# A change to a kernel

A Trainium2 kernel in Tile. Each change is traced through the code before it is run; then its result is given, and at the end why.

## The inputs

From the reference program:

~~~python
D_MODEL = 1024
BATCH = 1
SEQ = 2048
DEPTH = 1
D_MIX = D_MODEL
HEAD_DIM = 64
A_WIDTH = D_MIX // 4
A_BLOCKS = A_WIDTH // HEAD_DIM
A_BLOCK = HEAD_DIM
CONV_W = 4
LRU_C = 8.0
B_WIDTH = 3 * D_MIX // 8
B_HEADS = B_WIDTH // HEAD_DIM
B_DK = HEAD_DIM
B_DV = HEAD_DIM
B_FDIM = B_HEADS * B_DK
CHUNK = 64
C_WIDTH = D_MIX - A_WIDTH - B_WIDTH
C_HEADS = C_WIDTH // HEAD_DIM
C_HEAD = HEAD_DIM
C_LORA_W = 64
C_LORA_A = 64
C_LORA_G = 128
C_COLS = 3 * C_WIDTH + C_LORA_W + C_LORA_A + C_LORA_G
P_SIZES = (A_WIDTH, A_WIDTH, B_FDIM, B_FDIM, B_WIDTH, B_WIDTH, C_COLS)
P_WIDTH = 2 * A_WIDTH + 2 * B_FDIM + 2 * B_WIDTH + C_COLS
D_FF = -(-8 * D_MODEL // (3 * 256)) * 256
NORM_EPS = 1e-6
GN_EPS = 64e-5
kernel_name = 'hybrid_rglru_hgrn2_rwkv7_block'
_first_inputs = setup_inputs
_narrow_inputs = setup_inputs
~~~

The reference program's inputs, by name, type and shape:

~~~text
x: float32 [1, 2048, 1024]
c: float32 [1, 1024]
norm1_g: float32 [1, 1024]
norm2_g: float32 [1, 1024]
ada_w: float32 [1, 1024, 6144]
ada_b: float32 [1, 6144]
w_in: float32 [1, 1024, 3456]
conv_w: float32 [1, 4, 256]
conv_b: float32 [1, 256]
rg_w: float32 [1, 4, 64, 64]
rg_b: float32 [1, 256]
ig_w: float32 [1, 4, 64, 64]
ig_b: float32 [1, 256]
lru_lam: float32 [1, 256]
hgrn_lb: float32 [1, 384]
rwkv_mu: float32 [1, 1408]
rwkv_w0: float32 [1, 384]
rwkv_w_up: float32 [1, 64, 384]
rwkv_a0: float32 [1, 384]
rwkv_a_up: float32 [1, 64, 384]
rwkv_g_up: float32 [1, 128, 384]
rwkv_k_k: float32 [1, 384]
rwkv_k_a: float32 [1, 384]
rwkv_r_k: float32 [1, 6, 64]
rwkv_lnx_w: float32 [1, 384]
rwkv_lnx_b: float32 [1, 384]
mix_beta: float32 [1, 1024]
w_out: float32 [1, 1024, 1024]
ffn_w_gate: float32 [1, 1024, 2816]
ffn_w_up: float32 [1, 1024, 2816]
ffn_w_down: float32 [1, 2816, 1024]
final_g: float32 [1024]
~~~

## The kernel

This version passes the check below.

~~~python
from contextlib import contextmanager
from itertools import chain, islice, zip_longest
import numpy as np
import concourse.bass as bass
import concourse.tile as tile
from concourse import mybir
from concourse._compat import with_exitstack
F = mybir.dt.float32
R = mybir.dt.float32r
I8 = mybir.dt.int8
AF = mybir.ActivationFunctionType
OP = mybir.AluOpType
PSUM = bass.MemoryType.PSUM
T = 2048
D = 1024
FF = 2816
TB = 512
KC = D // 128
NB = T // TB
NF = FF // 128
NIN = 27
NCH = TB // 64
NG = TB // 128
EPS = 1e-6
GN_EPS = 64e-5
DEC = 0.6065306597126334
PCOLS = {}
IN_ORDER = (25, 26, 19, 16, 22, 7, 4, 10, 13, 0, 2, 20, 17, 23, 8, 5, 11, 14, 1, 3, 21, 18, 24, 9, 6, 12, 15)
def _param_cols():
    n = 0
    for name, k in (("c", 8), ("n1", 8), ("n2", 8), ("ada_b", 48), ("conv_w", 8), ("conv_b", 2), ("rg_b", 2),
                    ("ig_b", 2), ("lam", 2), ("lb", 3), ("mu", 11), ("w0", 3), ("a0", 3), ("k_k", 3), ("k_a", 3),
                    ("r_k", 3), ("lnx_w", 3), ("lnx_b", 3), ("beta", 8), ("final_g", 8)):
        PCOLS[name] = (n, n + k)
        n += k
    return n
NPAR = _param_cols()
@with_exitstack
def hybrid_kernel(ctx, tc, x, par, ada_w, w_in, rgw, igw, w_up, a_up, g_up, w_out,
                  w_gate, w_upf, w_down, cst, msk, out):
    nc = tc.nc
    V, A, G, PE, SP = nc.vector, nc.scalar, nc.gpsimd, nc.tensor, nc.sync
    cp = ctx.enter_context(tc.tile_pool(name="cp", bufs=1))
    dp = ctx.enter_context(tc.tile_pool(name="dp", bufs=1))
    mp = ctx.enter_context(tc.tile_pool(name="mp", bufs=1))
    pp = ctx.enter_context(tc.tile_pool(name="pp", bufs=1, space=PSUM))
    clock = {"feed": 0, "mix": 1000000, "dense": 2000000}
    @contextmanager
    def level(name):
        outer = tc.cur_priority
        tc.cur_priority = clock[name]
        yield
        clock[name] = tc.cur_priority
        tc.cur_priority = outer
    def act(o, i, f=AF.Copy, **k):
        return A.activation(o, i, f, **k)
    def stt(o, a, s, b, op0, op1):
        return V.scalar_tensor_tensor(o, a, s, b, op0=op0, op1=op1)
    def ts(o, a, s1, s2, op0, op1):
        return V.tensor_scalar(o, a, s1, s2, op0=op0, op1=op1)
    NBUF = {"tr": 10, "th": 8}
    def tile_of(tag, dt=F):
        return mp.tile([128, 520], dt, name=tag, bufs=NBUF[tag])
    def tr_():
        return tile_of("tr")[:, 0:TB]
    def tr65_():
        return tile_of("tr").rearrange("p (c t) -> p c t", t=65)
    def th_():
        return tile_of("th")[:, 0:TB]
    def bank(tag, bufs):
        return pp.tile([128, 512], F, name=tag, bufs=bufs)
    def pm_():
        return bank("pm", 2)
    def ph_():
        return bank("ph", 2)
    def xs_():
        return dp.tile([128, TB], F, name="xs", bufs=11)
    def parts_():
        return dp.tile([128, TB], R, name="hh", bufs=16), dp.tile([128, TB], R, name="hl", bufs=16)
    P = cp.tile([128, NPAR], F, name="P")
    SP.dma_start(P, par)
    def pc(name, i=0):
        a, b = PCOLS[name]
        assert a + i < b
        return P[:, a + i:a + i + 1]
    def pcs(name):
        a, b = PCOLS[name]
        return P[:, a:b]
    C = mp.tile([128, 384 + 520], F, name="C")
    SP.dma_start(C, cst[:, 128:])
    ident = C[:, 0:128]
    cen = C[:, 128:256]
    gmask = C[:, 256:384]
    d0 = C[:, 384:904]
    M = mp.tile([128, 6, TB // 2], I8, name="M")
    def raw_w(src):
        w = dp.tile([128, TB], F, name="wr", bufs=3)
        SP.dma_start(w[:, :src.shape[1]], src)
        return w
    for l in range(0, 6, 2):
        V.tensor_copy(M[:, l:l + 2, :].rearrange("p l t -> p (l t)"), raw_w(msk[:, l * TB // 2:l * TB // 2 + TB]))
    cs = cp.tile([128, 8], F, name="cs")
    act(cs, pcs("c"), AF.Sigmoid)
    V.tensor_mul(cs, cs, pcs("c"))
    ab = PCOLS["ada_b"][0]
    Q = cp.tile([128, 80], F, name="Q")
    A1, B1 = Q[:, 64:72], Q[:, 72:80]
    aones = cp.tile([128, 128], R, name="aones")
    V.memset(aones.bitcast(F), 1.0)
    bones = cp.tile([128, 128], R, name="bones")
    V.tensor_copy(bones, raw_w(cst[:, 0:128])[:, 0:128])
    ones = cp.tile([128, 128], F, name="ones")
    V.memset(ones, 1.0)
    epsc = cp.tile([128, 3], F, name="epsc")
    V.memset(epsc[:, 0:1], EPS)
    V.memset(epsc[:, 1:2], GN_EPS)
    V.memset(epsc[:, 2:3], 1e-12)
    eps_n, eps_g, eps_k = epsc[:, 0:1], epsc[:, 1:2], epsc[:, 2:3]
    Q2 = cp.tile([128, 32], F, name="Q2")
    omu, nkk, oka, lb, olb = Q[:, 0:11], Q[:, 11:14], Q[:, 14:17], Q[:, 17:20], Q[:, 20:23]
    sp, nsp8, sp8 = Q[:, 24:26], Q[:, 26:28], Q[:, 28:30]
    s1, s2, s3 = Q[:, 32:35], Q[:, 35:38], Q[:, 38:41]
    A2, B2, G1, G2 = Q2[:, 0:8], Q2[:, 8:16], Q2[:, 16:24], Q2[:, 24:32]
    ts(omu, pcs("mu"), -1.0, 1.0, OP.mult, OP.add)
    ts(nkk, pcs("k_k"), -1.0, None, OP.mult, OP.bypass)
    ts(oka, pcs("k_a"), -1.0, 1.0, OP.mult, OP.add)
    V.tensor_sub(s1, pcs("lb"), pcs("lb"))
    act(s1, s1, AF.Exp)
    V.reciprocal(s2, s1)
    V.tensor_mul(s1, s1, s2)
    V.tensor_sub(lb, s1, s1)
    ts(olb, lb, -1.0, 1.0, OP.mult, OP.add)
    act(s1[:, 0:2], pcs("lam"), AF.Abs)
    act(s1[:, 0:2], s1[:, 0:2], AF.Exp, scale=-1.0)
    ts(s2[:, 0:2], s1[:, 0:2], 1.0, None, OP.add, OP.bypass)
    act(s3[:, 0:2], s2[:, 0:2], AF.Ln)
    ts(s2[:, 0:2], s2[:, 0:2], -1.0, None, OP.add, OP.bypass)
    ts(sp, s2[:, 0:2], 0.0, None, OP.is_equal, OP.bypass)
    V.tensor_add(s2[:, 0:2], s2[:, 0:2], sp)
    V.tensor_add(s3[:, 0:2], s3[:, 0:2], sp)
    V.reciprocal(s2[:, 0:2], s2[:, 0:2])
    V.tensor_mul(s3[:, 0:2], s3[:, 0:2], s2[:, 0:2])
    V.tensor_mul(s3[:, 0:2], s3[:, 0:2], s1[:, 0:2])
    ts(s2[:, 0:2], pcs("lam"), -1.0, 0.0, OP.mult, OP.max)
    V.tensor_add(sp, s2[:, 0:2], s3[:, 0:2])
    ts(nsp8, sp, -8.0, None, OP.mult, OP.bypass)
    ts(sp8, sp, 8.0, None, OP.mult, OP.bypass)
    wau = mp.tile([128, 384], F, name="wau")
    SP.dma_start(wau[0:64], w_up)
    SP.dma_start(wau[64:128], a_up)
    gup = mp.tile([128, 384], F, name="gup")
    SP.dma_start(gup, g_up)
    rgt = mp.tile([128, 2, 128], F, name="rgt")
    igt = mp.tile([128, 2, 128], F, name="igt")
    for j in range(2):
        SP.dma_start(rgt[:, j, :], rgw[j])
        SP.dma_start(igt[:, j, :], igw[j])
    ADA = {0: B1, 1: A1, 2: G1, 3: B2, 4: A2, 5: G2}
    def ada_tile(w, part, half, k):
        c = part * D + half * 512
        SP.dma_start(w, ada_w[k * 128:(k + 1) * 128, c:c + 512])
    def ada_scale(part):
        if part in (1, 4):
            dst = ADA[part]
            stt(dst, dst, 1.0, pcs("n1" if part == 1 else "n2"), OP.add, OP.mult)
    def ada_pe(part, half, tile):
        h = slice(half * 4, half * 4 + 4)
        dst, o = ADA[part], ab + part * 8
        p = ph_()
        for k in range(KC):
            w = tile()
            ada_tile(w, part, half, k)
            for j in range(4):
                PE.matmul(p[:, j:j + 1], w[:, j * 128:(j + 1) * 128], cs[:, k:k + 1], start=(k == 0 and j == 0),
                          stop=False, skip_group_check=True)
            yield
        V.tensor_add(dst[:, h], p[:, 0:4], P[:, o:o + 8][:, h])
    def ada_dve(part, half, tile):
        h = slice(half * 4, half * 4 + 4)
        dst, o = ADA[part], ab + part * 8
        with level("feed"):
            acc = xs_()
        for k in range(KC):
            with level("feed"):
                w = tile()
                ada_tile(w, part, half, k)
                if k:
                    stt(acc, w, cs[:, k:k + 1], acc, OP.mult, OP.add)
                else:
                    ts(acc, w, cs[:, k:k + 1], None, OP.mult, OP.bypass)
            yield
        with level("feed"):
            p = bank("pd", 2)
            for j in range(4):
                PE.matmul(p[:, j:j + 1], acc[:, j * 128:(j + 1) * 128], ones[:, 0:1], start=(j == 0), stop=False,
                          skip_group_check=True)
            V.tensor_add(dst[:, h], p[:, 0:4], P[:, o:o + 8][:, h])
    def ada_rest():
        for part in range(2, 6):
            for half in range(2):
                yield from ada_dve(part, half, lambda: dp.tile([128, TB], F, name="wr", bufs=3))
            with level("feed"):
                ada_scale(part)
    def split(src, hi, lo):
        act(hi, src)
        G.tensor_sub(lo, src, hi.bitcast(F))
    def split_v(src, hi, lo):
        act(hi, src)
        V.tensor_sub(lo, src, hi.bitcast(F))
    def w_parts():
        return dp.tile([128, TB], R, name="wh", bufs=4), dp.tile([128, TB], R, name="wl", bufs=4)
    def load_w(src, fn):
        ws = []
        with level("feed"):
            for c in range(0, src.shape[1], TB):
                n = min(TB, src.shape[1] - c)
                w = raw_w(src[:, c:c + n])
                hi, lo = w_parts()
                fn(w[:, :n], hi[:, :n], lo[:, :n])
                ws.append((hi, lo))
        return ws
    def project(h, ws):
        p = bank("pd", 2)
        n, tot = 0, 3 * len(h)
        with level("dense"):
            for k, (hh, hl) in enumerate(h):
                wh, wl = ws[k // 4]
                c = slice((k % 4) * 128, (k % 4 + 1) * 128)
                for a, b in ((wh, hh), (wh, hl), (wl, hh)):
                    PE.matmul(p, a[:, c], b, start=(n == 0), stop=(n == tot - 1))
                    n += 1
        return p
    def blocksum(src, p, tag):
        hi = tile_of(tag, R)[:, 0:TB]
        lo = tile_of(tag, R)[:, 0:TB]
        split_v(src, hi, lo)
        PE.matmul(p, bones, hi, start=True, stop=False)
        return p, PE.matmul(p, bones, lo, start=False, stop=True)
    def order(i, j):
        tc.add_manual_dep(i.ins, j.ins.name,
                          mybir.DependencyInfo(mybir.DependencyClass.NoSync, mybir.DependencyReason.DATA),
                          reason="order")
    def rsqrt_of(r, p, scale, eps):
        p, mm = p
        table = A.preload_act_table_set("natural_log_exp_and_others")
        order(table, mm)
        order(act(r, p, AF.Ln, scale=scale, bias=eps), table)
        act(r, r, AF.Exp, scale=-0.5)
        return r
    def square_sum(s, t):
        q = xs_()
        act(q, t, AF.Square)
        if s is None:
            return q
        V.tensor_add(s, s, q)
        return s
    def rstd_of(s):
        hi, lo = w_parts()
        split_v(s, hi, lo)
        p = bank("pd", 2)
        PE.matmul(p, aones, hi, start=True, stop=False)
        mm = PE.matmul(p, aones, lo, start=False, stop=True)
        r = dp.tile([128, TB], F, name="rstd", bufs=2)
        return rsqrt_of(r, (p, mm), 1.0 / D, eps_n)
    def load_x(src, b, k):
        t = xs_()
        SP.dma_start(t, src[k, :, b * TB:(b + 1) * TB])
        return t
    def x_stats(bs, step):
        for b in bs:
            s = None
            for k in range(KC):
                with level("feed"):
                    s = square_sum(s, load_x(x, b, k))
                if k % step == step - 1:
                    yield
            with level("feed"):
                RS[b] = rstd_of(s)
    def make_h(xt, rs, gain, shift):
        hs = []
        def low(k, t, hi, lo):
            stt(lo, t, shift[:, k:k + 1], hi.bitcast(F), OP.add, OP.subtract)
            hs.append((hi, lo))
        todo = []
        for k in range(KC):
            t = xs_()
            stt(t, xt(k), gain[:, k:k + 1], rs, OP.mult, OP.mult)
            hi, lo = parts_()
            act(hi, t, AF.Identity, bias=shift[:, k:k + 1])
            todo.append((k, t, hi, lo))
            if k > 1:
                low(*todo.pop(0))
        for a in todo:
            low(*a)
        return hs
    pcar = cp.tile([128, 11], F, name="pcar")
    V.memset(pcar, 0.0)
    Hc = cp.tile([128, 3, 64], F, name="Hc")
    V.memset(Hc, 0.0)
    pd = tc.dram_tile([NIN, 128, T], F, name="pd")
    yd = tc.dram_tile([KC, 128, T], F, name="yd")
    def load_p(t, c, b):
        SP.dma_start(t, pd[c, :, b * TB:(b + 1) * TB])
        return t
    def shifted(b, i, t):
        p = tile_of("tr")
        V.tensor_copy(p[:, 7:8], pcar[:, i:i + 1])
        load_p(p[:, 8:520], 16 + i, b)
        V.tensor_copy(pcar[:, i:i + 1], p[:, 519:520])
        act(t, p[:, 8:520], AF.Copy, scale=omu[:, i:i + 1])
        stt(t, p[:, 7:519], pc("mu", i), t, OP.mult, OP.add)
        return t
    def lora(b):
        t1 = mp.tile([128, TB], F, name="l1", bufs=1)
        shifted(b, 9, t1)
        act(t1[0:64], t1[0:64], AF.Tanh)
        t2 = mp.tile([128, TB], F, name="l2", bufs=1)
        shifted(b, 10, t2)
        act(t2, t2, AF.Sigmoid)
        return t1, t2
    HD = ((slice(0, 64), slice(64, 128)), (slice(64, 128), slice(0, 64)))
    def after(i, j):
        tc.add_manual_dep(i.ins, j.ins.name,
                          mybir.DependencyInfo(mybir.DependencyClass.NoSync, mybir.DependencyReason.DATA),
                          reason="a whole-array product between two row tiles")
    def c64(t):
        return t.rearrange("p (c t) -> p c t", t=64)
    def rwkv(b, pr, lr):
        cols = slice(pr * 128, (pr + 1) * 128)
        l1, l2 = lr
        k = shifted(b, 3 + pr, tr_())
        pz = pm_()
        PE.matmul(pz, wau[0:64, cols], l1[0:64], start=True, stop=True)
        sc = tr65_()
        V.memset(sc[:, :, 0:1], 0.0)
        act(sc[:, :, 1:65], c64(pz), AF.Sigmoid, bias=pc("w0", pr))
        pz = pm_()
        PE.matmul(pz, wau[64:128, cols], l1[64:128], start=True, stop=True)
        a = tr_()
        act(a, pz, AF.Sigmoid, bias=pc("a0", pr))
        cum = tr65_()
        V.tensor_tensor_scan(cum.rearrange("p c t -> p (c t)"), d0, sc.rearrange("p c t -> p (c t)"), 0.0,
                             op0=OP.mult, op1=OP.add)
        E = tr65_()
        act(E, cum, AF.Exp, scale=-DEC)
        Ei = tr_()
        act(c64(Ei), cum[:, :, 1:65], AF.Exp, scale=DEC)
        sq = tr_()
        act(sq, k, AF.Square, scale=pc("k_k", pr))
        rn = rsqrt_of(sq, blocksum(sq, pm_(), "tr"), 1.0, eps_k)
        kap = tr_()
        stt(kap, k, nkk[:, pr:pr + 1], rn, OP.mult, OP.mult)
        KG = mp.tile([128, 2, NCH, 128], F, name="KG", bufs=1)
        BK = mp.tile([128, NCH, 128], F, name="BK", bufs=1)
        GB = mp.tile([128, NCH, 128], F, name="GB", bufs=1)
        VS = mp.tile([128, 2, NCH, 64], F, name="VS", bufs=1)
        for e in range(2):
            s, o = HD[e]
            V.tensor_mul(KG[s, e, :, 0:64], c64(kap)[s], E[s, :, 0:64])
        stt(kap, kap, -1.0, a, OP.mult, OP.mult)
        for e in range(2):
            s, o = HD[e]
            V.tensor_mul(BK[s, :, e * 64:e * 64 + 64], c64(kap)[s], c64(Ei)[s])
        ts(a, a, pc("k_a", pr), oka[:, pr:pr + 1], OP.mult, OP.add)
        V.tensor_mul(k, k, a)
        for e in range(2):
            s, o = HD[e]
            V.tensor_mul(BK[s, :, 64 - e * 64:128 - e * 64], c64(k)[s], c64(Ei)[s])
        r = shifted(b, pr, tr_())
        for e in range(2):
            s, o = HD[e]
            V.tensor_mul(KG[s, e, :, 64:128], c64(r)[s], E[s, :, 1:65])
        we = mp.tile([128, NCH], F, name="we", bufs=2)
        V.tensor_copy(we, E[:, :, 64])
        stt(r, r, pc("r_k", pr), k, OP.mult, OP.mult)
        v = shifted(b, 6 + pr, tr_())
        pb, _ = blocksum(r, pm_(), "tr")
        p = pm_()
        for g in range(NG):
            PE.matmul(p[:, g * 128:(g + 1) * 128], v[:, g * 128:(g + 1) * 128], cen, start=True, stop=True)
        p4 = p.rearrange("p (g v) -> p g v", v=128)
        for e in range(2):
            s, o = HD[e]
            for par in range(2):
                src = p4[par * 64:par * 64 + 64, :, e * 64:e * 64 + 64]
                if e:
                    V.tensor_copy(VS[o, e, par:NCH:2, :], src)
                else:
                    act(VS[o, e, par:NCH:2, :], src)
        bonus = v
        V.tensor_mul(bonus, v, pb)
        for q in range(0, NCH, 4):
            for e in range(2):
                s, o = HD[e]
                p = pm_()
                for c in range(q, q + 4):
                    PE.matmul(p[:, (c - q) * 128:(c - q + 1) * 128], BK[s, c, :], KG[s, e, c, :], start=True, stop=True)
                pv = p.rearrange("p (c t) -> p c t", t=128)
                V.tensor_mul(GB[s, q:q + 4, :], pv[s], gmask[s, None, :].to_broadcast([64, 4, 128]))
                V.tensor_mul(KG[o, e, q:q + 4, :], pv[o], gmask[o, None, :].to_broadcast([64, 4, 128]))
        for q in range(0, NCH, 4):
            p = pm_()
            for c in range(q, q + 4):
                PE.transpose(p[:, (c - q) * 128:(c - q + 1) * 128], BK[:, c, :], ident)
            act(BK[:, q:q + 4, :], p.rearrange("p (c t) -> p c t", t=128))
        nd = tc.dram_tile([128, NCH, 64], F, name=f"nd{b}_{pr}")
        SP.dma_start(nd, GB[:, :, 0:64])
        NL = mp.tile([32, 32, 32], F, name="NL", bufs=1)
        for blk in range(4):
            b2 = blk % 2
            SP.dma_start(NL[blk * NCH:(blk + 1) * NCH],
                         nd[32 * blk:32 * blk + 32, :, 32 * b2:32 * b2 + 32].rearrange("j c i -> c j i"))
        V.memset(NL.rearrange("p a b -> p (a b)")[:, 0:1024:33], 1.0)
        for j in range(1, 31):
            n = 31 - j
            tmp = mp.tile([32, 240], F, name="ftmp", bufs=1)
            tv = tmp[:, :n * j].rearrange("p (c i) -> p c i", i=n)
            V.tensor_mul(tv, NL[:, 0:j, j:j + 1].to_broadcast([32, j, n]),
                         NL[:, j:j + 1, j + 1:32].to_broadcast([32, j, n]))
            V.tensor_add(NL[:, 0:j, j + 1:32], NL[:, 0:j, j + 1:32], tv)
        xd = tc.dram_tile([32, 32, 32], F, name=f"xd{b}_{pr}")
        SP.dma_start(xd, NL)
        for blk in range(4):
            b2 = blk % 2
            SP.dma_start(GB[32 * blk:32 * blk + 32, :, 32 * b2:32 * b2 + 32],
                         xd[blk * NCH:(blk + 1) * NCH].rearrange("l c i -> c l i"))
        XT = tr_().rearrange("p (two c t) -> p two c t", two=2, t=32)
        X1, TTt = XT[:, 0], XT[:, 1]
        for e in range(2):
            lo, up = slice(64 * e, 64 * e + 32), slice(64 * e + 32, 64 * e + 64)
            for c in range(NCH):
                V.transpose(X1[lo, c, :], GB[lo, c, 0:32])
            p = pm_()
            pv = p.rearrange("p (c t) -> p c t", t=64)
            for c in range(NCH):
                PE.matmul(pv[up, c, 0:32], GB[lo, c, 32:64], X1[lo, c, :], start=True, stop=True)
            V.tensor_copy(TTt[up], pv[up, :, 0:32])
            p = pm_()
            pv = p.rearrange("p (c t) -> p c t", t=64)
            for c in range(NCH):
                PE.matmul(pv[lo, c, 0:32], TTt[up, c, :], GB[up, c, 32:64], start=True, stop=True)
            V.tensor_copy(GB[lo, :, 32:64], pv[lo, :, 0:32])
        for e in range(2):
            s, o = HD[e]
            V.tensor_copy(VS[s, e, 0, :], Hc[s, pr, :])
        py = bank("py", 1)
        for c in range(NCH):
            pcn = pp.tile([128, 3, 64], F, name="pc", bufs=1)
            for e in range(2):
                s, o = HD[e]
                PE.matmul(pcn[s, 0, :], KG[:, e, c, 0:64], VS[:, e, c, :], start=True, stop=True)
            hw = mp.tile([128, 64], F, name="hw", bufs=2)
            w = we[:, c:c + 1]
            for e in range(2):
                s, o = HD[e]
                act(hw[s], VS[s, e, c, :], AF.Copy, scale=w[s])
            rs = mp.tile([128, 64], F, name="rs", bufs=2)
            V.tensor_copy(rs, pcn[:, 0, :])
            prev = None
            for e in range(2):
                s, o = HD[e]
                i1 = PE.matmul(pcn[s, 1, :], GB[s, c, 0:64], rs[s], start=True, stop=True)
                if prev is not None:
                    after(i1, prev)
                prev = PE.matmul(py[s, c * 64:c * 64 + 64], VS[:, e, c, :], KG[:, e, c, 64:128], start=(c == 0),
                                 stop=False, skip_group_check=True)
                after(prev, i1)
            V.tensor_copy(VS[0:64, 0, c, :], pcn[0:64, 1, :])
            V.tensor_copy(VS[64:128, 1, c, :], pcn[64:128, 1, :])
            last = None
            for e in range(2):
                s, o = HD[e]
                i1 = PE.matmul(py[s, c * 64:c * 64 + 64], VS[s, e, c, :], GB[s, c, 64:128], start=False, stop=True,
                               skip_group_check=True)
                i2 = PE.matmul(pcn[s, 2, :], BK[:, c, e * 64:e * 64 + 64], VS[:, e, c, :], start=True, stop=True)
                after(i2, i1)
                if last is not None:
                    after(i1, last)
                last = i2
            for e in range(2):
                s, o = HD[e]
                dst = VS[s, e, c + 1, :] if c + 1 < NCH else Hc[s, pr, :]
                stt(dst, pcn[s, 2, :], w[s], hw[s], OP.mult, OP.add)
        y = tr_()
        act(y, py)
        sq = tr_()
        act(sq, y, AF.Square)
        rn = rsqrt_of(sq, blocksum(sq, pm_(), "tr"), 1.0 / 64, eps_g)
        V.tensor_mul(y, y, rn)
        ts(y, y, pc("lnx_w", pr), pc("lnx_b", pr), OP.mult, OP.add)
        V.tensor_add(y, y, bonus)
        pg = pm_()
        PE.matmul(pg, gup[:, cols], l2, start=True, stop=True)
        stt(y, pg, pc("beta", 5 + pr), y, OP.mult, OP.mult)
        SP.dma_start(yd[5 + pr, :, b * TB:(b + 1) * TB], y)
    Sc = cp.tile([128, 3, 64], F, name="Sc")
    V.memset(Sc, 0.0)
    def hgrn(b, pr):
        p = load_p(th_(), 7 + pr, b)
        f = th_()
        act(f, p, AF.Sigmoid)
        k = th_()
        act(k, p, AF.Sigmoid, scale=-1.0)
        ts(f, f, olb[:, pr:pr + 1], lb[:, pr:pr + 1], OP.mult, OP.add)
        ts(k, k, olb[:, pr:pr + 1], None, OP.mult, OP.bypass)
        p = load_p(th_(), 4 + pr, b)
        q = th_()
        stt(q, p, 0.125, f, OP.mult, OP.mult)
        qk = th_()
        stt(qk, p, 0.125, k, OP.mult, OP.mult)
        v = load_p(th_(), 10 + pr, b)
        pb, _ = blocksum(qk, ph_(), "th")
        od = qk
        V.tensor_mul(od, v, pb)
        VS = mp.tile([128, 2, NCH, 64], F, name="VS2", bufs=1)
        AQ = mp.tile([128, 2, NCH, 64], F, name="AQ", bufs=1)
        p = ph_()
        for g in range(NG):
            PE.transpose(p[:, g * 128:(g + 1) * 128], v[:, g * 128:(g + 1) * 128], ident)
        p4 = p.rearrange("p (g v) -> p g v", v=128)
        for e in range(2):
            s, o = HD[e]
            for par in range(2):
                act(VS[o, e, par:NCH:2, :], p4[par * 64:par * 64 + 64, :, e * 64:e * 64 + 64])
        dl = th_()
        dv, off = f, 0
        for l in range(6):
            w = 1 << l
            nb = TB // (2 * w)
            qv = q.rearrange("p (n two w) -> p n two w", two=2, w=w)
            kv = k.rearrange("p (n two w) -> p n two w", two=2, w=w)
            ev = dv.rearrange("p (n two) -> p n two", two=2)
            p = ph_(), ph_()
            nc_ = 32 // w
            for c in range(NCH):
                for e in range(2):
                    s, o = HD[e]
                    PE.matmul(p[e][o, c * 32:c * 32 + 32], k[s, c * 64:c * 64 + 64],
                              qv[s, c * nc_:(c + 1) * nc_, 1, :], start=True, stop=True)
            for e in range(2):
                s, o = HD[e]
                if l == 0:
                    V.memset(AQ[o, e], 0.0)
                A_ = AQ[o, e].rearrange("p c t -> p (c t)").rearrange("p (n two w) -> p n two w", two=2, w=w)
                V.copy_predicated(A_[:, :, 1, :], M[o, l, :].rearrange("p (n w) -> p n w", w=w),
                                  p[e][o, 0:TB // 2].rearrange("p (n w) -> p n w", w=w))
            V.tensor_mul(qv[:, :, 1, :], qv[:, :, 1, :], ev[:, :, 0:1].to_broadcast([128, nb, w]))
            G.tensor_mul(kv[:, :, 0, :], kv[:, :, 0, :], ev[:, :, 1:2].to_broadcast([128, nb, w]))
            nd = dl[:, off:off + nb]
            G.tensor_mul(nd, ev[:, :, 0], ev[:, :, 1])
            dv, off = nd, off + nb
        for e in range(2):
            s, o = HD[e]
            act(AQ[s, e], c64(q)[s])
        KT = c64(th_())
        p = ph_()
        for g in range(NG):
            PE.transpose(p[:, g * 128:(g + 1) * 128], k[:, g * 128:(g + 1) * 128], ident)
        p4 = p.rearrange("p (g v) -> p g v", v=128)
        for e in range(2):
            s, o = HD[e]
            for par in range(2):
                act(KT[o, par:NCH:2, :], p4[par * 64:par * 64 + 64, :, e * 64:e * 64 + 64])
        for e in range(2):
            s, o = HD[e]
            p = ph_()
            for c in range(NCH):
                PE.matmul(p[s, c * 64:c * 64 + 64], KT[o, c, :], VS[o, e, c, :], start=True, stop=True)
            V.tensor_copy(VS[s, e, 0, :], Sc[s, pr, :])
            for c in range(NCH):
                dst = VS[s, e, c + 1, :] if c + 1 < NCH else Sc[s, pr, :]
                stt(dst, VS[s, e, c, :], dv[s, c:c + 1], p[s, c * 64:c * 64 + 64], OP.mult, OP.add)
        po = ph_()
        for e in range(2):
            s, o = HD[e]
            for c in range(NCH):
                PE.matmul(po[s, c * 64:c * 64 + 64], VS[:, e, c, :], AQ[:, e, c, :], start=True, stop=True)
        V.tensor_add(od, od, po)
        sq = th_()
        act(sq, od, AF.Square)
        rn = rsqrt_of(sq, blocksum(sq, ph_(), "th"), 1.0 / 64, eps_n)
        V.tensor_mul(od, od, rn)
        p = load_p(th_(), 13 + pr, b)
        sg = th_()
        act(sg, p, AF.Sigmoid)
        V.tensor_mul(sg, p, sg)
        stt(od, od, pc("beta", 2 + pr), sg, OP.mult, OP.mult)
        SP.dma_start(yd[2 + pr, :, b * TB:(b + 1) * TB], od)
    ccar = cp.tile([128, 2, 3], F, name="ccar")
    V.memset(ccar, 0.0)
    hcar = cp.tile([128, 2], F, name="hcar")
    V.memset(hcar, 0.0)
    def rglru(b, j):
        up = tile_of("th")
        V.tensor_copy(up[:, 5:8], ccar[:, j, :])
        load_p(up[:, 8:520], j, b)
        V.tensor_copy(ccar[:, j, :], up[:, 517:520])
        up = up[:, 5:520]
        u = th_()
        ts(u, up[:, 0:TB], pc("conv_w", j), pc("conv_b", j), OP.mult, OP.add)
        for i in range(1, 4):
            stt(u, up[:, i:i + TB], pc("conv_w", 2 * i + j), u, OP.mult, OP.add)
        p = ph_()
        PE.matmul(p, rgt[:, j, :], u, start=True, stop=True)
        r = th_()
        act(r, p, AF.Sigmoid, bias=pc("rg_b", j))
        p = ph_()
        PE.matmul(p, igt[:, j, :], u, start=True, stop=True)
        i_ = th_()
        act(i_, p, AF.Sigmoid, bias=pc("ig_b", j))
        V.tensor_mul(u, u, i_)
        th = i_
        act(th, r, AF.Tanh, scale=sp8[:, j:j + 1])
        a = th_()
        act(a, r, AF.Exp, scale=nsp8[:, j:j + 1])
        act(r, a, AF.Square)
        stt(th, r, 1.0, th, OP.add, OP.mult)
        act(th, th, AF.Sqrt)
        if b == 0:
            V.memset(th[:, 0:1], 1.0)
        V.tensor_mul(u, u, th)
        y = th_()
        V.tensor_tensor_scan(y, a, u, hcar[:, j:j + 1], op0=OP.mult, op1=OP.add)
        V.tensor_copy(hcar[:, j:j + 1], y[:, TB - 1:TB])
        p = load_p(th_(), 2 + j, b)
        g = th_()
        act(g, p, AF.Square)
        ts(g, g, 0.044715, 1.0, OP.mult, OP.add)
        V.tensor_mul(g, p, g)
        act(g, g, AF.Sigmoid, scale=1.5957691216057308)
        V.tensor_mul(g, p, g)
        V.tensor_mul(y, y, g)
        sq = th_()
        act(sq, y, AF.Square)
        rn = rsqrt_of(sq, blocksum(sq, ph_(), "th"), 1.0 / 64, eps_n)
        stt(y, y, pc("beta", j), rn, OP.mult, OP.mult)
        SP.dma_start(yd[j, :, b * TB:(b + 1) * TB], y)
    def w_in_products(h, cols, side):
        for n, c in enumerate(cols):
            ws = load_w(w_in[c], split if len(h) > 1 else split_v)
            for i, b in enumerate(h):
                p = project(h[b], ws)
                with level("feed"):
                    t = xs_()
                    if (n + i) % 2:
                        act(t, p)
                    else:
                        V.tensor_copy(t, p)
                    SP.dma_start(pd[c, :, b * TB:(b + 1) * TB], t)
                next(side, None)
    def mixers(b):
        with level("mix"):
            lr = lora(b)
            rwkv(b, 0, lr)
            hgrn(b, 0)
            rglru(b, 0)
            rwkv(b, 1, lr)
            hgrn(b, 1)
            rglru(b, 1)
            rwkv(b, 2, lr)
            hgrn(b, 2)
    def load_y(b):
        ys = []
        for k in range(KC):
            t = load_x(yd, b, k)
            y = parts_()
            split(t, *y)
            ys.append(y)
        return ys
    def w_out_products(b, ys, before):
        x1, s = [], None
        for d in range(KC):
            ws = load_w(w_out[d], split)
            t = load_x(x, b, d)
            p = project(ys, ws)
            stt(t, p, G1[:, d:d + 1], t, OP.mult, OP.add)
            if d == 0:
                before()
            s = square_sum(s, t)
            x1.append(t)
        return x1, rstd_of(s)
    def ffn_up(h, f):
        p = project(h, load_w(w_gate[f], split))
        t = xs_()
        act(t, p, AF.Silu)
        p = project(h, load_w(w_upf[f], split))
        V.tensor_mul(t, p, t)
        g = parts_()
        split(t, *g)
        return g
    def ffn(b, x1, rs):
        h = make_h(lambda k: x1[k], rs, A2, B2)
        gs, s, ys = [], None, None
        for f0 in range(0, NF, 4):
            n = min(4, NF - f0)
            while len(gs) < min(f0 + n + (2 if f0 + n + 2 >= NF else 1), NF):
                gs.append(ffn_up(h, len(gs)))
            if len(gs) == NF and ys is None and b + 1 < NB:
                ys = load_y(b + 1)
            for d in range(KC):
                p = project(gs[f0:f0 + n], load_w(w_down[d][:, f0 * 128:(f0 + n) * 128], split))
                stt(x1[d], p, G2[:, d:d + 1], x1[d], OP.mult, OP.add)
                if f0 + n == NF:
                    s = square_sum(s, x1[d])
        def final_norm():
            rs = rstd_of(s)
            for d in range(KC):
                stt(x1[d], x1[d], pc("final_g", d), rs, OP.mult, OP.mult)
                SP.dma_start(out[d, :, b * TB:(b + 1) * TB], x1[d])
        return ys, final_norm
    def drain(it):
        for _ in it:
            pass
    RS = {}
    with level("feed"):
        xt, xsum = [], None
        for k in range(KC):
            xt.append(load_x(x, 0, k))
            xsum = square_sum(xsum, xt[k])
        RS[0] = rstd_of(xsum)
        drain(zip_longest(ada_pe(1, 0, tr_), ada_dve(0, 0, th_), ada_dve(1, 1, tr_), ada_dve(0, 1, th_)))
        ada_scale(1)
    def norm1(b):
        with level("feed"):
            return make_h((lambda k: xt[k]) if b == 0 else (lambda k: load_x(x, b, k)), RS.pop(b), A1, B1)
    side = ada_rest()
    NT = 4
    for b0 in range(0, NB, 2):
        h = {b0: norm1(b0)}
        if b0 + 1 < NB:
            nh = 8 if b0 == 0 else 3
            head, rest = IN_ORDER[:nh], IN_ORDER[nh:-NT]
            ahead = x_stats([b0 + 1] if b0 == 0 else [], 2)
            w_in_products(h, head, chain(ahead, side))
            drain(ahead)
            h1 = {b0 + 1: norm1(b0 + 1)}
            w_in_products(h1, head, side)
            h.update(h1)
            ahead = x_stats(range(b0 + 2, min(b0 + 4, NB)), 1)
            w_in_products(h, rest, chain(islice(side, 16), ahead, side))
            drain(ahead)
            w_in_products({b0: h[b0]}, IN_ORDER[-NT:], side)
            w_in_products(h1, IN_ORDER[-NT:], side)
        else:
            w_in_products(h, IN_ORDER, side)
    drain(side)
    mixers(0)
    with level("feed"):
        ys, before = load_y(0), lambda: None
    for b in range(NB):
        if b + 1 < NB:
            mixers(b + 1)
        with level("feed"):
            ys, before = ffn(b, *w_out_products(b, ys, before))
    before()
def _arrays(inputs):
    f = {k: np.asarray(v) for k, v in inputs.items()}
    cols = {"c": f["c"], "n1": f["norm1_g"], "n2": f["norm2_g"], "ada_b": f["ada_b"], "conv_w": f["conv_w"],
            "conv_b": f["conv_b"], "rg_b": f["rg_b"], "ig_b": f["ig_b"], "lam": f["lru_lam"], "lb": f["hgrn_lb"],
            "mu": f["rwkv_mu"], "w0": f["rwkv_w0"], "a0": f["rwkv_a0"], "k_k": f["rwkv_k_k"], "k_a": f["rwkv_k_a"],
            "r_k": f["rwkv_r_k"], "lnx_w": f["rwkv_lnx_w"], "lnx_b": f["rwkv_lnx_b"], "beta": f["mix_beta"],
            "final_g": f["final_g"]}
    par = np.concatenate([cols[n].reshape(-1, 128) for n in PCOLS], axis=0).T
    def chunks(w):
        k, n = w.shape
        return w.reshape(k // 128, 128, n // 128, 128).transpose(2, 1, 0, 3).reshape(n // 128, 128, k)
    def diag(w):
        o = np.zeros((2, 128, 128), w.dtype)
        for j in range(2):
            o[j, :64, :64] = w[2 * j]
            o[j, 64:, 64:] = w[2 * j + 1]
        return o
    cst = np.zeros((128, 512 + 520), np.float32)
    i = np.arange(128)
    same = (i[:, None] // 64 == i[None, :] // 64).astype(np.float32)
    cst[:, 128:256] = np.eye(128)
    cst[:, 0:128] = same
    cst[:, 256:384] = np.eye(128) - same / 64
    s, t = (i % 64)[:, None], np.arange(64)[None, :]
    cst[:, 384:448] = s < t
    cst[:, 448:512] = s <= t
    cst[:, 512:] = (np.arange(520) % 65 != 0)[None, :]
    msk = []
    for l in range(6):
        m = ((s < t) & (((s ^ t) >> l) == 1)).reshape(128, 64 >> (l + 1), 2, 1 << l)[:, :, 1, :].reshape(128, 1, 32)
        msk.append(np.tile(m, (1, NCH, 1)).reshape(128, TB // 2))
    msk = np.concatenate(msk, axis=1).astype(np.float32)
    a = {"x": f["x"][0].T.reshape(KC, 128, T), "par": par, "ada_w": f["ada_w"][0],
         "w_in": chunks(f["w_in"][0]), "rgw": diag(f["rg_w"][0]), "igw": diag(f["ig_w"][0]),
         "w_up": f["rwkv_w_up"][0], "a_up": f["rwkv_a_up"][0], "g_up": f["rwkv_g_up"][0], "w_out": chunks(f["w_out"][0]),
         "w_gate": chunks(f["ffn_w_gate"][0]), "w_upf": chunks(f["ffn_w_up"][0]), "w_down": chunks(f["ffn_w_down"][0]),
         "cst": cst, "msk": msk}
    return {k: np.ascontiguousarray(v) for k, v in a.items()}
def kernel(**inputs):
    import concourse.bacc as bacc
    from concourse.bass_utils import run_bass_kernel_spmd
    nc = bacc.Bacc("TRN2", target_bir_lowering=False, num_devices=1)
    arrays = {f"in_{k}": v for k, v in _arrays(inputs).items()}
    args = [nc.dram_tensor(k, v.shape, mybir.dt.from_np(v.dtype), kind="ExternalInput").ap()
            for k, v in arrays.items()]
    args.append(nc.dram_tensor("out", (KC, 128, T), F, kind="ExternalOutput").ap())
    with tile.TileContext(nc) as tc:
        hybrid_kernel(tc, *args)
    r = run_bass_kernel_spmd(nc, [arrays], core_ids=[0])
    return np.ascontiguousarray(r.results[0]["out"].reshape(D, T).T).reshape(1, T, D)
~~~

## The check

Each version is built for the chip and then run in the instruction-level simulator with its race detector on. The run must end, and the outputs must be finite and agree with the reference within bounds. A version can fail by a data race, a semaphore race, a deadlock, NaN or inf, wrong values, a read of memory that it has not written, or a refusal by the build. The simulator fills memory that was never written with NaN and refuses most reads of bytes that still belong to an earlier tile. Tile gives a tile its slot at its first write; tiles of one tag take their slots in the order in which the code first writes them, while other ready work may be reordered; a deadlock over slots is found when the kernel is built. The race detector takes semaphore waits and drains, with what follows from them, as order. Queue order serves between TensorE's matmuls and transposes, except in the row-tile case below; on another engine it does not order a compute instruction's write after an earlier compute instruction's read, whatever the distance. It also counts as data races, when nothing orders them, two engines on one PSUM bank and 32-partition quadrant, reads included; two matmuls from different row tiles of one tiling mode into one bank and quadrant; and two Pool instructions in which different Q7 cores both read or both write the same 16 partitions, the cores being counted from each operand's start partition. A wait on an engine's compute instruction covers its earlier compute instructions. Most reads of SBUF or PSUM bytes last written under another tensor's name are refused, padding included.

## Change 1, to the kernel above

~~~diff
--- before.py
+++ after.py
@@ -201,6 +201,7 @@
                 yield from ada_dve(part, half, lambda: dp.tile([128, TB], F, name="wr", bufs=3))
             with level("feed"):
                 ada_scale(part)
+    ALL, HALVES = slice(0, TB), (slice(0, TB // 2), slice(TB // 2, TB))
     def split(src, hi, lo):
         act(hi, src)
         G.tensor_sub(lo, src, hi.bitcast(F))
@@ -219,15 +220,15 @@
                 fn(w[:, :n], hi[:, :n], lo[:, :n])
                 ws.append((hi, lo))
         return ws
-    def project(h, ws):
-        p = bank("pd", 2)
+    def project(h, ws, sl=ALL):
+        p = bank("pd", 2)[:, sl]
         n, tot = 0, 3 * len(h)
         with level("dense"):
             for k, (hh, hl) in enumerate(h):
                 wh, wl = ws[k // 4]
                 c = slice((k % 4) * 128, (k % 4 + 1) * 128)
                 for a, b in ((wh, hh), (wh, hl), (wl, hh)):
-                    PE.matmul(p, a[:, c], b, start=(n == 0), stop=(n == tot - 1))
+                    PE.matmul(p, a[:, c], b[:, sl], start=(n == 0), stop=(n == tot - 1))
                     n += 1
         return p
     def blocksum(src, p, tag):
@@ -239,29 +240,32 @@
     def order(i, j):
         tc.add_manual_dep(i.ins, j.ins.name,
                           mybir.DependencyInfo(mybir.DependencyClass.NoSync, mybir.DependencyReason.DATA),
-                          reason="order")
+                          reason="order of issue")
     def rsqrt_of(r, p, scale, eps):
         p, mm = p
-        table = A.preload_act_table_set("natural_log_exp_and_others")
+        table = A.preload_act_table_set("natural_log")
         order(table, mm)
         order(act(r, p, AF.Ln, scale=scale, bias=eps), table)
         act(r, r, AF.Exp, scale=-0.5)
         return r
-    def square_sum(s, t):
+    def square_sum(s, t, sl=ALL):
         q = xs_()
-        act(q, t, AF.Square)
+        act(q[:, sl], t[:, sl], AF.Square)
         if s is None:
             return q
-        V.tensor_add(s, s, q)
+        V.tensor_add(s[:, sl], s[:, sl], q[:, sl])
         return s
-    def rstd_of(s):
+    def rstd_of(s, sl=ALL, r=None):
         hi, lo = w_parts()
-        split_v(s, hi, lo)
-        p = bank("pd", 2)
+        hi, lo = hi[:, sl], lo[:, sl]
+        split_v(s[:, sl], hi, lo)
+        p = bank("pd", 2)[:, sl]
         PE.matmul(p, aones, hi, start=True, stop=False)
         mm = PE.matmul(p, aones, lo, start=False, stop=True)
-        r = dp.tile([128, TB], F, name="rstd", bufs=2)
-        return rsqrt_of(r, (p, mm), 1.0 / D, eps_n)
+        if r is None:
+            r = dp.tile([128, TB], F, name="rstd", bufs=2)
+        rsqrt_of(r[:, sl], (p, mm), 1.0 / D, eps_n)
+        return r
     def load_x(src, b, k):
         t = xs_()
         SP.dma_start(t, src[k, :, b * TB:(b + 1) * TB])
@@ -276,17 +280,18 @@
                     yield
             with level("feed"):
                 RS[b] = rstd_of(s)
-    def make_h(xt, rs, gain, shift):
-        hs = []
+    def make_h(xt, rs, gain, shift, sl=ALL, hs=None):
+        hs = [] if hs is None else hs
         def low(k, t, hi, lo):
-            stt(lo, t, shift[:, k:k + 1], hi.bitcast(F), OP.add, OP.subtract)
-            hs.append((hi, lo))
+            stt(lo[:, sl], t[:, sl], shift[:, k:k + 1], hi[:, sl].bitcast(F), OP.add, OP.subtract)
         todo = []
         for k in range(KC):
             t = xs_()
-            stt(t, xt(k), gain[:, k:k + 1], rs, OP.mult, OP.mult)
-            hi, lo = parts_()
-            act(hi, t, AF.Identity, bias=shift[:, k:k + 1])
+            stt(t[:, sl], xt(k)[:, sl], gain[:, k:k + 1], rs[:, sl], OP.mult, OP.mult)
+            if k == len(hs):
+                hs.append(parts_())
+            hi, lo = hs[k]
+            act(hi[:, sl], t[:, sl], AF.Identity, bias=shift[:, k:k + 1])
             todo.append((k, t, hi, lo))
             if k > 1:
                 low(*todo.pop(0))
@@ -669,7 +674,7 @@
         return ys
     def w_out_products(b, ys, before):
         x1, s = [], None
-        for d in range(KC):
+        for d in range(KC - NHALF):
             ws = load_w(w_out[d], split)
             t = load_x(x, b, d)
             p = project(ys, ws)
@@ -678,23 +683,37 @@
                 before()
             s = square_sum(s, t)
             x1.append(t)
-        return x1, rstd_of(s)
-    def ffn_up(h, f):
-        p = project(h, load_w(w_gate[f], split))
-        t = xs_()
-        act(t, p, AF.Silu)
-        p = project(h, load_w(w_upf[f], split))
-        V.tensor_mul(t, p, t)
-        g = parts_()
-        split(t, *g)
-        return g
-    def ffn(b, x1, rs):
-        h = make_h(lambda k: x1[k], rs, A2, B2)
-        gs, s, ys = [], None, None
+        rs, h = None, None
+        for sl in HALVES:
+            for d in range(KC - NHALF, KC):
+                ws = load_w(w_out[d], split)
+                if len(x1) == d:
+                    x1.append(load_x(x, b, d))
+                t = x1[d]
+                p = project(ys, ws, sl)
+                stt(t[:, sl], p, G1[:, d:d + 1], t[:, sl], OP.mult, OP.add)
+                square_sum(s, t, sl)
+            rs = rstd_of(s, sl, rs)
+            h = make_h(lambda k: x1[k], rs, A2, B2, sl, h)
+        return x1, h
+    def ffn_up(h, fs, parts=(ALL,)):
+        ws = [(load_w(w_gate[f], split), load_w(w_upf[f], split)) for f in fs]
+        ts_ = [xs_() for f in fs]
+        gs = [parts_() for f in fs]
+        for sl in parts:
+            for (wg, wu), t, (hi, lo) in zip(ws, ts_, gs):
+                p = project(h, wg, sl)
+                act(t[:, sl], p, AF.Silu)
+                p = project(h, wu, sl)
+                V.tensor_mul(t[:, sl], p, t[:, sl])
+                split(t[:, sl], hi[:, sl], lo[:, sl])
+        return gs
+    def ffn(b, x1, h):
+        gs, s, ys = ffn_up(h, (0, 1), HALVES), None, None
         for f0 in range(0, NF, 4):
             n = min(4, NF - f0)
             while len(gs) < min(f0 + n + (2 if f0 + n + 2 >= NF else 1), NF):
-                gs.append(ffn_up(h, len(gs)))
+                gs += ffn_up(h, (len(gs),))
             if len(gs) == NF and ys is None and b + 1 < NB:
                 ys = load_y(b + 1)
             for d in range(KC):
@@ -725,6 +744,7 @@
             return make_h((lambda k: xt[k]) if b == 0 else (lambda k: load_x(x, b, k)), RS.pop(b), A1, B1)
     side = ada_rest()
     NT = 4
+    NHALF = 3
     for b0 in range(0, NB, 2):
         h = {b0: norm1(b0)}
         if b0 + 1 < NB:
~~~

### Trace

**Step 1. The diff by hunk.**
- `ALL, HALVES`: new slices 0:512, and (0:256, 256:512).
- `project(h, ws, sl)`: writes a column slice of a "pd" bank and reads `b[:, sl]`.
- `order`: only the reason string changes.
- `rsqrt_of`: preloads the set "natural_log" instead of "natural_log_exp_and_others".
- `square_sum`, `rstd_of`, `make_h`: sliced; `rs` and `hs` can be carried over from a first half. Tags xs, wh, wl, pd, rstd, hh, hl.
- `w_out_products`: d = 0..4 whole, then d = 5..7 once per half, with `rstd_of` and `make_h` per half.
- `ffn_up(h, fs, parts)`: loads all weights for `fs` first, then loops over the halves.
- `ffn`: begins with `ffn_up(h, (0, 1), HALVES)`; the rest go one f at a time.
- `NHALF = 3`, set in the kernel body.

**Step 2. Names.** Is `NHALF` bound before use? `w_out_products` is a closure called in the last loop, after `NHALF = 3` has run. `HALVES` is bound before any call. Both exist.

**Step 3. project on a half.** `p = bank("pd", 2)[:, sl]` is [128, 256] fp32, 1 KiB inside one 2 KiB bank. The moving operand is [128, 256] and the stationary one [128, 128]. The first matmul has start, which clears the bits of the bank; no other group is open there, since each call takes its own tile. Readers take only `p`, the written columns.

**Step 4. The activation table.** `rsqrt_of` runs Ln, then Exp. If "natural_log" lacks Exp, another table must be active for the Exp. The Trainium skill's ScalarE page says that the back end puts a load before every activation that needs one, so Exp would cost a switch rather than give a wrong result. The skill's table does not list a set of exactly this name; whether the helper knows it is not visible in the printed lines. This stays a small open risk.

**Step 5. The sums and rstd by halves.** At d = 0, `s` is None, so `square_sum` returns q written on all 512 columns. d = 1..4 add whole tiles. In half 0, d = 5..7 add 0:256 of `s`, and `rstd_of(s, sl, None)` allocates `r` and writes 0:256. In half 1, 256:512 are finished and the same `r` is filled. Each half of `s` receives 8 squares in total. `square_sum` discards its return value there, but `s` is updated in place. In the half calls q is written and read on `sl` only. No unwritten byte is read.

**Step 6. make_h by halves.** With `hs` None, `k == len(hs)` holds for k = 0..7 and eight pairs are appended. In half 1 `hs` has eight, so none is allocated and `hs[k]` is reused. `low` writes `lo[:, sl]` from `t[:, sl]` and `hi[:, sl]`. The norm1 call passes ALL and gets the same list in the same order. After half 1 all columns of h are written.

**Step 7. Slots of xs (11) in half 0.** Live: eight `x1`, `s` (its second half is still needed), and the t tiles of `make_h`. At k = 2 the code wants t2 while t0 and t1 are live: 8 + 1 + 3 = 12. Does that lock? The release of t0 needs `low(0)`, which reads t0 and hi0 and writes lo0. It needs no later xs tile, and lo0 is the first hl tile wanted. It is ready work that may go ahead of the write of t2. The wait for a slot therefore ends; 11 suffices.

**Step 8. hh and hl (16).** The `ys` hold 8 until the half-1 projects are done, and h takes 8 in half 0: 16. The preceding block's gs are finished by its down products, which come earlier. The g pairs of `ffn_up` follow the last read of `ys`. That fits.

**Step 9. w_out weights.** Each `load_w(w_out[d], split)` has 1024 columns, so `range(0, 1024, 512)` gives two wh and two wl. Each set is read by one project immediately after it. With bufs=4 two sets are in flight. `rstd_of` takes one more of each for a short time. No cycle, and half 1 reloads its weights.

**Step 10. ffn_up(h, (0, 1), HALVES).** `ws` is built for both f before any project:
- w_gate[0]: wh tiles 1, 2
- w_upf[0]: wh tiles 3, 4
- w_gate[1]: wh tiles 5, 6
- w_upf[1]: wh tiles 7, 8

The same holds for wl. `w_parts` gives each tag `bufs=4`, and the diff does not touch that line. Which reads release tile 1? `project(h, wg, sl)` for f = 0 runs in half 0 and again in half 1, so tile 1 lives until the half-1 product.

The first six pd tiles in code order are:
- P1 = gate 0, half 0
- P2 = up 0, half 0
- P3 = gate 1, half 0
- P4 = up 1, half 0
- P5 = gate 0, half 1
- P6 = up 0, half 1

P1 and P2 run with wh 1..4. P3 reads wh tiles 5 and 6. Tile 5 is first written by the `act(hi, src)` of its `load_w` and needs a slot. All four slots hold tiles 1..4, each of which still has a reader in P5 or P6.

**Step 11. Can P5 go before P3?** P5 is a new tile of tag "pd", and tiles of one tag are first written in code order, so P5's first matmul comes after P3's and P4's. P3's first matmul reads `wh` of gate 1, which is tile 5. Hence tile 5 waits for the release of one of tiles 1..4, that release waits for P5 or P6, P5 waits for P3, and P3 waits for tile 5. The cycle closes. Priorities do not help, because both edges are hard. The "wh" users that come before this point have released their slots, so four is the most available.

**Step 12. Remaining places.** The later calls `ffn_up(h, (len(gs),))` hold gate and up of one f: 4 wh, 4 wl, read once each. The first project releases two, so no cycle. `ts_` takes two xs tiles beside eight `x1`: 10 of 11. Any earlier leftover of `s` is released after the second `rstd_of`. The `split` slices run act and Pool on the same 256 columns, with data dependencies between them.

**Step 13. Weighing.** The values, sums and slices are consistent. The one firm fault is the weight lifetime in the first `ffn_up` of block 0: eight wh tiles needed across both halves with four slots, tied by the pd order. It depends on no timing, and it would be found over slots when the kernel is built. The unseen acceptance of "natural_log" is the only competitor, as a refusal. The forecast is a deadlock.

Verdict before the run: it deadlocks (chance of passing: 4 in 100).

### Result

The version deadlocked.

~~~text
DeadlockException: Deadlock detected!
Tile wr_10167 (needed by I-10168, InstDMACopy from kernel.py::98) is waiting for a slot of tag 'wr' (without tag= or offset=, a tile's tag is its name) of pool 'dp' (bufs=3); all of that tag's slots are held by wr_10149, wr_10155, wr_10161.
Tile wh_10151 (needed by I-10153, InstActivation from kernel.py::56) is waiting for a slot of tag 'wh' (without tag= or offset=, a tile's tag is its name) of pool 'dp' (bufs=4); all of that tag's slots are held by wh_10127, wh_10133, wh_10139, wh_10145.
If the tiles on a line above must be live at the same time, raise bufs= for their tag or give some of them another tag.
  line 822, in kernel: with tile.TileContext(nc) as tc:
~~~

## Trying a fix

Steps 10 and 11 found this: wh_10151 fits tile 5, the first of w_gate[1], and holders 10127, 10133, 10139 and 10145 fit tiles 1 to 4. wr_10167 is blocked behind it. A repair must end each weight's life within one half, as the w_out loop does.

~~~diff
--- before.py
+++ after.py
@@ -698,12 +698,11 @@
         return x1, h
     def ffn_up(h, fs, parts=(ALL,)):
-        ws = [(load_w(w_gate[f], split), load_w(w_upf[f], split)) for f in fs]
         ts_ = [xs_() for f in fs]
         gs = [parts_() for f in fs]
         for sl in parts:
-            for (wg, wu), t, (hi, lo) in zip(ws, ts_, gs):
-                p = project(h, wg, sl)
+            for f, t, (hi, lo) in zip(fs, ts_, gs):
+                p = project(h, load_w(w_gate[f], split), sl)
                 act(t[:, sl], p, AF.Silu)
-                p = project(h, wu, sl)
+                p = project(h, load_w(w_upf[f], split), sl)
                 V.tensor_mul(t[:, sl], p, t[:, sl])
                 split(t[:, sl], hi[:, sl], lo[:, sl])
~~~

Each weight set now has two wh and two wl tiles and one project as its reader, so the orders of wh and pd agree and four slots suffice. No space is added; f = 0 and 1 load their weights twice. The xs count of 11 during the half-0 make_h was not named in the deadlock message. What remains is a fault hidden behind the build, above all the set "natural_log" before an Exp. A pass is likely. Chance of passing: 82 in 100.

The patched version passed the check.

The pass confirms that four `wh` and four `wl` slots suffice once each weight set has one reader; the patched version was not run on a chip. The patch cures the fault and keeps both halves and the pair f = 0, 1. It gives up sharing one weight load between the halves: four sets are loaded twice. The try's "must" is too strict: by the printed code, running both halves of f = 0 before f = 1 would also need only four slots of each tag, though no run tried it.

## Why change 1 failed

The rule comes from the stated check: a tile gets its slot at its first write, and tiles of one tag are first written in code order, so a slot whose release lies behind the tile waiting for it never comes free. Before the change `ffn_up` took one f and each weight set was read by one `project` right after its load. That the "pd" order closes the cycle is read from the code; the message names only `wh` and `wr`.

On a chip. The build stops while the instructions are being ordered, so no program exists and nothing reaches a chip.

The trace in hindsight. Steps 10 and 11 decided it, and they hold. The trace left out the `wr` tag (`bufs=3`), which the message also lists, but that stop only follows from the `wh` one. Step 4 left open whether the helper accepts "natural_log"; the patched version keeps the name and passed, which settles it for the check. Step 7's count of 12 against 11 `xs` slots ended in no deadlock, in line with its closing argument: the patched version leaves that loop and `bufs=11` as they are.

To carry over. When a loop reads tiles loaded beforehand again in a later pass, count every tile that stays live until that pass against its tag's `bufs`, and check whether its last reader stands, by tag order or by data, behind work that needs the next slot.
